# A change to a kernel

A Trainium2 kernel in raw Bass. Each change is traced through the code before it is run; then its result is given, and at the end why.

## The inputs

From the reference program:

~~~python
D_MODEL = 1024
BATCH = 1
SEQ = 512
DEPTH = 1
EPS = 1e-6
NEG_INF = -1e30
N_ATTN_HEADS = 8
ATTN_HEAD_DIM = 64
ATTN_V_DIM = 2 * ATTN_HEAD_DIM
QK_WIDTH = N_ATTN_HEADS * 2 * ATTN_HEAD_DIM
ATTN_WIDTH = N_ATTN_HEADS * ATTN_V_DIM
ROT_DIM = ATTN_HEAD_DIM // 4
ROPE_THETA = 500000.0
Q_BLOCK = 128
POOL_WINDOWS = (2, 4, 8, 16)
N_POOL_GROUPS = len(POOL_WINDOWS)
POOL_WIDTH = D_MODEL
POOL_GROUP_DIM = POOL_WIDTH // N_POOL_GROUPS
IN_WIDTH = 2 * QK_WIDTH + ATTN_WIDTH + POOL_WIDTH
N_BRANCHES = 2
N_MOD = 6
PEER_HEADS = 8
N_KEYS = 128
N_EXPERTS = N_KEYS * N_KEYS
PEER_QUERY_DIM = 256
PEER_HALF = PEER_QUERY_DIM // 2
PEER_TOPK = 16
PEER_TOKEN_BLOCK = 128
kernel_name = "hybrid_pool_diffattn_peer_block"
_drawn_inputs = setup_inputs
def setup_inputs(seed: int = 0) -> dict:
    key = jax.random.key(seed)
    ks = jax.random.split(key, 26)
    f32 = jnp.float32
    D, L = D_MODEL, DEPTH
    def nrm(k, shape, scale):
        return jax.random.normal(k, shape, f32) * scale
    return {
        'x': nrm(ks[0], (BATCH, SEQ, D), 1.0),
        'c': nrm(ks[1], (BATCH, D), 1.0),
        'positions': jax.random.randint(ks[2], (BATCH, 1), 0, 4096, jnp.int32) + jnp.arange(SEQ, dtype=jnp.int32)[None, :],
        'norm_mix_gain': 1.0 + nrm(ks[3], (L, D), 0.05),
        'norm_ffn_gain': 1.0 + nrm(ks[4], (L, D), 0.05),
        'w_ada': nrm(ks[5], (L, D, N_MOD * D), D ** -0.5),
        'b_ada': nrm(ks[6], (L, N_MOD * D), 0.02),
        'w_in': nrm(ks[7], (L, D, IN_WIDTH), D ** -0.5),
        'w_gate': nrm(ks[8], (L, D, N_BRANCHES * D), D ** -0.5),
        'b_gate': nrm(ks[9], (L, N_BRANCHES * D), 0.02),
        'pool_w': nrm(ks[10], (L, N_POOL_GROUPS, POOL_GROUP_DIM, POOL_GROUP_DIM), POOL_GROUP_DIM ** -0.5),
        'pool_scale': 1.0 + nrm(ks[11], (L, POOL_WIDTH), 0.1),
        'lambda_q1': nrm(ks[12], (L, ATTN_HEAD_DIM), 0.1),
        'lambda_k1': nrm(ks[13], (L, ATTN_HEAD_DIM), 0.1),
        'lambda_q2': nrm(ks[14], (L, ATTN_HEAD_DIM), 0.1),
        'lambda_k2': nrm(ks[15], (L, ATTN_HEAD_DIM), 0.1),
        'attn_subln_gain': 1.0 + nrm(ks[16], (L, ATTN_WIDTH), 0.05),
        'w_branch_pool': nrm(ks[17], (L, POOL_WIDTH, D), POOL_WIDTH ** -0.5),
        'w_branch_attn': nrm(ks[18], (L, ATTN_WIDTH, D), ATTN_WIDTH ** -0.5),
        'w_out': nrm(ks[19], (L, D, D), D ** -0.5),
        'peer_w_query': nrm(ks[20], (L, D, PEER_HEADS * PEER_QUERY_DIM), D ** -0.5),
        'peer_sub_keys': nrm(ks[21], (L, 2, N_KEYS, PEER_HALF), PEER_HALF ** -0.5),
        'peer_down': nrm(ks[22], (L, N_EXPERTS, D), D ** -0.5),
        'peer_up': nrm(ks[23], (L, N_EXPERTS, D), 0.3),
        'final_norm_gain': 1.0 + nrm(ks[24], (D,), 0.05),
    }
def setup_inputs(seed=0):
    import zlib
    import numpy as np
    out = dict(_drawn_inputs(seed))
    spreads = {}
    factors = {'b_gate': 8.0,
     'lambda_q1': 3.389,
     'lambda_q2': 8.0,
     'lambda_k2': 3.013,
     'attn_subln_gain': 3.405,
     'norm_ffn_gain': 3.048}
    for name, (base, spread) in spreads.items():
        noise = np.random.default_rng([zlib.crc32(name.encode()), seed]).standard_normal(out[name].shape)
        drawn = base * np.exp(spread * noise) if base else spread * noise
        out[name] = __import__('jax').numpy.asarray(drawn.astype(out[name].dtype))
    for name, factor in factors.items():
        out[name] = (out[name] * factor).astype(out[name].dtype)
    return out
~~~

## The kernel

This version passes the check below. Parts that the changes do not touch are left out, as marked.

~~~python
import concourse.bass as bass
from concourse import mybir
from contextlib import ExitStack
import itertools
import numpy as np
P = 128
D = 1024
S = 512
KT = D // P
TB = S // P
CH = 256
HEADS = 8
HD = 64
# ... lines 14 to 17 left out
PH = 8
# ... lines 19 to 21 left out
GB = 2
# ... lines 23 to 25 left out
RING = 4
# ... lines 27 to 32 left out
STEP_DOTS = 2
# ... lines 34 to 42 stand in the diff
MAGIC = 12582912.0
# ... lines 44 to 46 left out
C_W = 401 + 128
# ... lines 48 to 54 stand in the diff
        if s == "q":
            plan += [(t, c) for c in range(4) for t in ("q", "k", "v")]
        elif s not in ("k", "v"):
            plan += [(s, c) for c in range(n)]
    return plan
CHUNKS = chunk_plan()
FIRST = {s: CHUNKS.index((s, 0)) for s, _ in STAGES}
ADA_LATE = {("xp", 1): 1, ("xp", 2): 1, ("xp", 3): 1, ("branchP", 0): 1, ("branchP", 1): 1, ("branchP", 2): 1,
            ("branchP", 3): 2, ("gateB", 0): 2, ("gateB", 1): 2, ("gateB", 2): 2, ("gateB", 3): 2}
def stream_plan():
    order = [("ada", j, r) for j in range(2) for r in range(4)]
    late = [("ada", j, r) for j in range(2, 6) for r in range(4)]
    for n, item in enumerate(CHUNKS):
        order.append(("w", n))
        for _ in range(ADA_LATE.get(item, 0)):
            order.append(late.pop(0))
    assert not late
    return order
# ... lines 73 to 82 stand in the diff
UNITS = [(h, qb) for h in range(HEADS) for qb in range(TB)]
UNIT_AT = {12 * c + s: 8 * c + n for c in range(4) for n, s in enumerate(PAIR_SLOTS[c])}
TURN_AT = {12 * (c - 1) + s: 4 * c + r for c in range(4) for r, s in enumerate((4, 7, 10, 13))}
POST_AT = 47
# ... lines 87 to 90 left out
def quads_before(i):
# ... lines 92 to 119 stand in the diff
TILE_AT = {(k, i): n for n, (k, i, _) in enumerate(TILES)}
def bank_plan():
    banks, at = [], {"wide": 0, "woven": 0}
    for kind, _, _ in TILES:
# ... lines 124 to 126 left out
    before = [max((m for m in range(n) if banks[m] == banks[n]), default=None) for n in range(len(banks))]
# ... lines 128 to 131 left out
    who = TILES[n][2]
    return who, sum(1 for t in TILES[:n + 1] if t[2] == who)
def layer(nc, consts, chans, rows, xT_d, pos_d, subk_d, ada_d, wdram, downT, down, up, x1d, gated, out):
# ... lines 135 to 137 left out
    with ExitStack() as ctx:
        def sem(name):
            return ctx.enter_context(nc.semaphore(name))
# ... lines 141 to 143 left out
        def place(name, shape, dt, kb):
            lead = int(kb * 1024) - base
            with ExitStack() as tmp:
                if lead > 0:
                    tmp.enter_context(nc.sbuf_tensor(name + "_lead", [P, lead // 4], f32))
                t = tmp.enter_context(nc.sbuf_tensor(name, shape, dt))
            return t
        low = [0.25]
        def small(name, shape, dt=f32):
# ... lines 153 to 159 left out
        ones = small("ones", [P, P])
# ... lines 161 to 166 left out
        modc = small("modc", [P, 48])
        scaleA = small("scaleA", [P, KT])
        scaleF = small("scaleF", [P, KT])
        eps_t = small("eps_t", [P, 1])
        neglam = small("neglam", [P, 1])
        lamt = small("lamt", [P, 4])
# ... lines 173 to 185 left out
        whi = place("whi", [P, 2, KT, CH], f32r, 36)
        wlo = place("wlo", [P, 2, KT, CH], f32r, 52)
        hT_hi = place("hT_hi", [P, KT, S], f32r, 68)
        hT_lo = place("hT_lo", [P, KT, S], f32r, 84)
        xT = place("xT", [P, KT, S], f32, 100)
        r1_hi = place("r1_hi", [P, KT, S], f32r, 100)
        r1_lo = place("r1_lo", [P, KT, S], f32r, 116)
# ... lines 193 to 205 left out
        ya_hi = place("ya_hi", [P, KT, S], f32r, 132)
        ya_lo = place("ya_lo", [P, KT, S], f32r, 148)
# ... lines 208 to 210 left out
        sigB = place("sigB", [P, KT, S], f32, 148)
# ... lines 212 to 224 stand in the diff
        s_all = place("s_all", [P, PH, 2, 2, NKEYS], f32, 100)
        at = [116.0]
        def scratch(name, shape, dt=f32, upto=132):
# ... lines 228 to 259 left out
        x1stage = place("x1stage", [P, TB, D], f32, 180)
        x1tok = place("x1tok", [P, TB, D], f32, 12)
# ... lines 262 to 265 left out
        bank = ctx.enter_context(nc.psum_tensor("bank", [P, 8, S], f32))
# ... lines 267 to 269 left out
        xR_in = sem("xR_in")
# ... lines 271 to 273 left out
        hi_ready = sem("hi_ready")
        lo_ready = sem("lo_ready")
        tile_ready = sem("tile_ready")
        act_emptied = sem("act_emptied")
        dve_emptied = sem("dve_emptied")
# ... lines 279 to 282 left out
        ada_done = sem("ada_done")
# ... lines 284 to 290 stand in the diff
        sin_arg = sem("sin_arg")
# ... lines 292 to 308 left out
        sig_ready = sem("sig_ready")
        o_ready = sem("o_ready")
        x1sq_ready = sem("x1sq_ready")
        h2_ready = sem("h2_ready")
        s1_done = sem("s1_done")
# ... lines 314 to 320 stand in the diff
        idx_ready = sem("idx_ready")
# ... lines 322 to 324 left out
        stream_in = [sem(f"stream_in{n}") for n in range(RING)]
# ... lines 326 to 346 left out
        def wait_emptied(eng, kind, index):
            who, n = emptied(kind, index)
            eng.wait_ge(act_emptied if who == "act" else dve_emptied, n)
        def raw_arrived(eng, n):
# ... lines 351 to 359 stand in the diff
            sp.dma_start(chan[:, :], chans).then_inc(const_in, 16)
            sp.dma_start(xT[:, :, :], xT_d).then_inc(xT_in, 16)
            for n, item in enumerate(STREAM):
# ... lines 363 to 371 left out
                sp.dma_start(raw[:, n % RAW_SLOTS, :], src).then_inc(raw_in[n % RAW_SLOTS], 16)
                if n == 2:
# ... lines 374 to 391 stand in the diff
                src = downT[n] if n < ET else up[(n - ET) * P:(n - ET + 1) * P, :]
                sp.dma_start(stream[:, n % RING, :], src).then_inc(stream_in[n % RING], 16)
# ... lines 394 to 400 stand in the diff
                    sp.dma_start(gain_row[:, :], rows[:, 0:D]).then_inc(fin_in, 16)
            for tb in range(TB):
                sp.wait_ge(out_ready, tb + 1)
                sp.dma_start(out[(tb + GB) % TB], yrow[:, (tb + GB) % TB, :]).then_inc(out_stored, 16)
            sp.wait_ge(out_stored, 16 * TB)
        @block.tensor
        def _(pe):
# ... lines 408 to 414 left out
            def mean(rhs, b=6):
                for k in range(len(rhs)):
                    last = pe.matmul(bank[:, b, :], ones[:, :], rhs[k], start=(k == 0),
                                     stop=(k == len(rhs) - 1))
                last.then_inc(mean_ready, 1)
# ... lines 420 to 496 left out
            def woven(g):
# ... lines 498 to 505 left out
# ... lines 506 to 516 stand in the diff
                        last = pe.transpose(bank[:, BANK[t], j * P:(j + 1) * P],
                                            src[:, 4 * half + j, tb * P:(tb + 1) * P], ident)
                    last.then_inc(tile_ready, 1)
                    t += 1
                return t
            def score(t, u):
                c = u % 8
                free_bank(t)
                if u == 0:
                    pe.wait_ge(pos_in, 48)
                wait_emptied(pe, "queryB" if u >= 8 else "queryA", 2 * c + 1)
                for tb in range(2):
                    for m in range(2):
                        last = pe.matmul(bank[:, BANK[t], (2 * tb + m) * P:(2 * tb + m + 1) * P],
                                         q2T[:, c % 2, m, tb * P:(tb + 1) * P], subk[:, m, :],
                                         start=True, stop=True)
                last.then_inc(tile_ready, 1)
                return t + 1
            t = 0
# ... lines 536 to 545 stand in the diff
                            pe.wait_ge(ada_acc, 6)
# ... lines 547 to 571 stand in the diff
# ... lines 572 to 579 left out
                elif stage == "v":
                    for tb in range(TB):
# ... lines 582 to 587 left out
                        last.then_inc(tile_ready, 1)
                        t += 1
                else:
                    for m in range(2):
                        free_bank(t)
# ... lines 593 to 614 stand in the diff
# ... lines 615 to 663 left out
        def _(act):
            def whi_make(n):
                if n >= len(CHUNKS):
                    return
                raw_arrived(act, AT["w", n])
                if n >= 2:
                    w_done(act, n - 2)
                act.activation(whi[:, n % 2], raw_w(n), ACT.Copy).then_inc(hi_ready, 1)
            def tile(kind, i):
# ... lines 673 to 683 stand in the diff
            act.wait_ge(xT_in, 16)
# ... lines 685 to 691 stand in the diff
                act.activation(hT_hi[:, k, :], tmp1[:, k, :], ACT.Identity, bias=modc[:, k:k + 1])\
                   .then_inc(ahi_ready, 1)
# ... lines 694 to 777 left out
            def woven_end():
                for h in (HEADS - 2, HEADS - 1):
                    o_high(h)
                woven_tile("gateB", 7)
                act.drain()
                for m in range(2):
                    act.activation(sigB[:, 4 * m:4 * m + 4, :], sigB[:, 4 * m:4 * m + 4, :], ACT.Sigmoid)\
# ... lines 785 to 803 stand in the diff
                src = tile("score", u)
                if u >= 8:
                    act.wait_ge(s1_done, u - 7)
                act.activation(s_all[:, u % 8].rearrange("p a b c -> p (a b c)"), src, ACT.Copy)\
                   .then_inc(act_emptied, 1)
            for n, (stage, c) in enumerate(CHUNKS):
                if WOVEN <= n < WOVEN_END:
                    for j in range(4):
                        woven(4 * (n - WOVEN) - 12 + j)
# ... lines 813 to 819 stand in the diff
                    for m in range(2):
                        act.activation(xpT[:, 2 * c + m, PADW:], tile(stage, 2 * c + m), ACT.Copy)\
# ... lines 822 to 824 left out
                elif stage == "gateA":
                    for m in range(2):
# ... lines 827 to 829 left out
                        act.wait_ge(part_ready, 8 + i + 1)
                        act.activation(r1_hi[:, i, :], pool_y[:, i % 2, :], ACT.Copy).then_inc(ahi_ready, 1)
                elif stage == "pool":
                    for i in range(8):
# ... lines 834 to 872 stand in the diff
                dst = share[:, n, :] if n < GB else picked[:, n - GB, 2, :]
                act.activation(dst, dst, ACT.Exp).then_inc(exp_done, 1)
# ... lines 875 to 943 left out
        def _(dve):
# ... lines 945 to 968 left out
            def wlo_make(n):
# ... lines 970 to 972 left out
# ... lines 973 to 979 stand in the diff
                        dve.wait_ge(lo_ready, n)
                    wlo_make(n)
                    dve.drain()
                    dve.sem_inc(raw_free, 1)
                for _, j, r in itertools.takewhile(lambda item: item[0] == "ada", STREAM[AT["w", n] + 1:]):
                    if r == 0 and j == 3:
                        ada_finish(j - 1)
                    ada_chunk(j, r)
            def tile(kind, i):
                t = TILE_AT[kind, i]
                dve.wait_ge(tile_ready, t + 1)
                return bank[:, BANK[t], :]
            def inverse_root(n, dst=rms1[:, :]):
                dve.wait_ge(root_ready, n + 1)
                dve.reciprocal(dst, dst)
                dve.drain()
            def lo_part(dst, src, hi, count, scalar=None, op=ALU.add):
                dve.wait_ge(ahi_ready, count)
                if scalar is None:
                    ins = dve.tensor_tensor(dst, src, hi.bitcast(f32), ALU.subtract)
                else:
                    ins = dve.scalar_tensor_tensor(dst, src, scalar, hi.bitcast(f32), op, ALU.subtract)
                return ins.then_inc(alo_ready, 1)
# ... lines 1003 to 1017 left out
            for k in range(KT + 1):
                if k < KT:
                    dve.scalar_tensor_tensor(tmp1[:, k, :], xT[:, k, :], scaleA[:, k:k + 1], rms1[:, :],
# ... lines 1021 to 1027 stand in the diff
            dve.memset(pool_w[:, :, 0:PADW], 0.0)
            dve.drain()
            dve.sem_inc(pads, 1)
# ... lines 1031 to 1140 left out
            def woven(g):
# ... lines 1142 to 1155 left out
                    ada_finish(5)
# ... lines 1157 to 1162 stand in the diff
                        ada_finish(3)
# ... lines 1164 to 1167 left out
                    continue
# ... lines 1169 to 1175 stand in the diff
                if (stage, c) == ("xp", 1):
# ... lines 1177 to 1190 left out
                elif stage == "branchP":
                    for m in range(2):
                        i = 2 * c + m
                        src = tile(stage, i)
# ... lines 1195 to 1216 stand in the diff
                        for m in range(2):
                            src = tile("gaterow", m)
                            if m == 0:
# ... lines 1220 to 1253 stand in the diff
            def dots(count, upto=GB * P):
                for g in range(done[0], min(done[0] + count, upto)):
                    b, k, slot = g // P, g % P, down_slot[g]
                    dve.wait_ge(ring_in[slot], 16 * down_round[g])
                    dve.tensor_tensor_reduce(out=ring[slot][:, :], in0=ring[slot][:, :],
                                             in1=h2row[:, b, :], scale=1.0, scalar=0.0, op0=ALU.mult,
# ... lines 1260 to 1272 stand in the diff
                    credit[0] -= ROUTE_PER_DOT
                    dots(1, P)
# ... lines 1275 to 1303 left out
            def stage1(half, c, fill):
                wait_emptied(dve, "score", 8 * half + c)
                rows_ = [(tb, m) for tb in range(2) for m in range(2)]
                top16([top_v[:, tb, c, m] for tb, m in rows_], [top_i[:, tb, c, m] for tb, m in rows_],
                      [s_all[:, c, tb, m] for tb, m in rows_], fill)
                dve.sem_inc(s1_done, 1)
# ... lines 1310 to 1372 left out
            def softmax(n):
# ... lines 1374 to 1377 left out
                dve.reciprocal(expsum[:, n, :], expsum[:, n, :])
# ... lines 1379 to 1391 stand in the diff
                stage2(n, fill)
            dve.sem_inc(routes_done, 1)
# ... lines 1394 to 1465 left out
        def _(pool):
# ... lines 1467 to 1471 left out
            for n in POOL_CHUNKS:
# ... lines 1473 to 1475 left out
                pool.tensor_tensor(wlo[:, n % 2].rearrange("p a b -> p (a b)"),
                                   raw_w(n).rearrange("p a b -> p (a b)"),
                                   whi[:, n % 2].bitcast(f32).rearrange("p a b -> p (a b)"), ALU.subtract)\
# ... lines 1479 to 1489 stand in the diff
# ... lines 1490 to 1514 left out
def kernel(**inputs):
# ... lines 1516 to 1549 left out
    t = {k: nc.dram_tensor("in_" + k, v.shape, mybir.dt.from_np(v.dtype), kind="ExternalInput").ap()
         for k, v in arrays.items()}
# ... lines 1552 to 1558 stand in the diff
    return r.results[0]["out"].reshape(1, S, D)
~~~

## The check

Each version is built for the chip and then run in the instruction-level simulator with its race detector on. The run must end, and the outputs must be finite and agree with the reference within bounds. A version can fail by a data race, a semaphore race, a deadlock, NaN or inf, wrong values, a read of memory that it has not written, or a refusal by the build. The simulator fills memory that was never written with NaN and refuses most reads of bytes that still belong to an earlier tile.

## Change 1, to the kernel above

~~~diff
--- before.py
+++ after.py
@@ -34,9 +34,11 @@
 DOTS_PICK = 8
 LATE_DOTS = 205
 ROUTE_PER_WLO = 4.5
-POOLED = 10
+POOLED = 5
+OUT_FILL = (3.5, 5.0, 2.5)
 ROUTE_PER_DOT = 1.4
-HALF = {"queryA": 0, "queryB": 1}
+HALF = {"mixA": 0, "outA": 0, "mixB": 1, "queryA": 0, "outB": 1, "queryB": 1}
+QUERIES = {"queryA": 0, "queryB": 1}
 HT = S // 2
 NEG = -3.0e38
 MASKED = -1.0e30
@@ -48,7 +50,7 @@
 K_C, K_BADA, K_BGATE, K_PSCALE, K_GMIX, K_GFFN, K_SUBLN = 0, 8, 56, 72, 80, 88, 96
 K_W = 104
 STAGES = (("xp", 4), ("gateA", 4), ("pool", 1), ("branchP", 4), ("q", 4), ("k", 4), ("v", 4),
-          ("gateB", 4), ("branchA", 4), ("out", 4), ("queryA", 8), ("queryB", 8))
+          ("gateB", 4), ("mixA", 4), ("outA", 4), ("mixB", 4), ("queryA", 8), ("outB", 4), ("queryB", 8))
 def chunk_plan():
     plan = []
     for s, n in STAGES:
@@ -73,10 +75,10 @@
 STREAM = stream_plan()
 AT = {item: n for n, item in enumerate(STREAM)}
 RAW_SLOTS = 3
-POOL_CHUNKS = [0] + list(range(FIRST["queryA"], FIRST["queryA"] + POOLED))
+POOL_CHUNKS = [0, FIRST["mixB"] + 1] + list(range(FIRST["queryA"], FIRST["queryB"] + POOLED))
 POOL_ITEMS = [AT["w", n] for n in POOL_CHUNKS]
 WOVEN = FIRST["q"]
-WOVEN_END = FIRST["branchA"]
+WOVEN_END = FIRST["mixA"]
 SLOTS = range(-12, 4 * (WOVEN_END - WOVEN) - 12)
 PAIR_SLOTS = ((0, 1, 3, 4, 6, 7, 9, 10), (0, 1, 3, 4, 6, 7, 9, 10), (0, 1, 3, 4, 6, 7, 9, 10),
               (0, 1, 2, 3, 4, 5, 6, 7))
@@ -92,28 +94,28 @@
     return sum(1 for step in QUAD_STEP if step < i)
 def quads_at(i):
     return [q for q, step in enumerate(QUAD_STEP) if step == i]
-def score_before(s, c):
-    return (8 * HALF[s] + c - 1,)
+SCORE_AFTER = {("outB", 0): 7}
+SCORE_AFTER.update({(s, c): 8 * h + c - 1 for s, h in QUERIES.items() for c in range(1, PH)})
 def tile_plan():
     tiles = []
     for s, c in CHUNKS:
-        if (s, c) == ("out", 1):
+        if (s, c) == ("outA", 1):
             tiles += [("gaterow", n, "dve") for n in range(2)]
-        if (s, c) == ("out", 3):
-            tiles += [("x1tok", 2 * n, "act") for n in range(4)]
         if (s, c) == ("queryA", 1):
-            tiles += [("x1tok", 2 * n + 1, "act") for n in range(4)]
-        if (s, c) == ("queryA", 4):
+            tiles += [("x1tok", n, "act") for n in range(4)]
+        if (s, c) == ("queryA", 3):
             tiles += [("h2tok", n, "act") for n in range(2 * GB)]
+        if (s, c) == ("queryB", 0):
+            tiles += [("x1tok", n, "act") for n in range(4, 8)]
         if s == "pool":
             tiles += [(s, n, "dve") for n in range(8)]
         elif s == "v":
             tiles += [(s, c * TB + tb, "act") for tb in range(TB)]
         else:
-            who = "dve" if s in ("branchP", "branchA", "out") else "act"
+            who = "dve" if s in ("branchP", "mixA", "mixB", "outA", "outB") else "act"
             tiles += [(s, 2 * c + n, who) for n in range(2)]
-        if s in HALF and (s, c) != ("queryA", 0):
-            tiles.append(("score",) + score_before(s, c) + ("act",))
+        if (s, c) in SCORE_AFTER:
+            tiles.append(("score", SCORE_AFTER[s, c], "act"))
     tiles.append(("score", 15, "act"))
     return tiles
 TILES = tile_plan()
@@ -212,13 +214,14 @@
         tmp1 = place("tmp1", [P, KT, S], f32, 164)
         xpT = place("xpT", [P, KT, PADW + S], f32, 164)
         o_tok = place("o_tok", [P, TB, D], f32, 164)
-        xR = place("xR", [P, KT, S], f32, 164)
-        sq2 = place("sq2", [P, 2, S], f32, 164)
+        xR = [place(f"xR{h}", [P, KT, HT], f32, 172 - 8 * h) for h in range(2)]
+        sq2 = [place(f"sq2_{h}", [P, 2, HT], f32, 172 - 8 * h) for h in range(2)]
         mergedP = place("mergedP", [P, KT, S], f32, 181)
         acc_ada = place("acc_ada", [P, 2, D], f32, 197)
         rms1 = place("rms1", [P, S], f32, 205)
-        tmpo = place("tmpo", [P, KT, S], f32, 132)
-        x1T = place("x1T", [P, KT, S], f32, 132)
+        rms2 = place("rms2", [P, HT], f32, 203)
+        tmpo = [place(f"tmpo{h}", [P, KT, HT], f32, 140 - 8 * h) for h in range(2)]
+        x1T = [place(f"x1T{h}", [P, KT, HT], f32, 140 - 8 * h) for h in range(2)]
         h2T = place("h2T", [P, KT, S], f32, 148)
         q2T = place("q2T", [P, 2, 2, HT], f32, 176)
         wmat = place("wmat", [P, ET, DT], f32, 12)
@@ -284,7 +287,6 @@
         sq_ready = sem("sq_ready")
         mean_ready = sem("mean_ready")
         root_ready = sem("root_ready")
-        root_used = sem("root_used")
         part_ready = sem("part_ready")
         ahi_ready = sem("ahi_ready")
         alo_ready = sem("alo_ready")
@@ -314,7 +316,7 @@
         routes_done = sem("routes_done")
         qraw_free = sem("qraw_free")
         pads = sem("pads")
-        x1_stored = sem("x1_stored")
+        x1_stored = [sem("x1a_stored"), sem("x1b_stored")]
         gate_stored = sem("gate_stored")
         logit_ready = sem("logit_ready")
         exp_done = sem("exp_done")
@@ -351,9 +353,11 @@
             eng.wait_ge(raw_in[n % RAW_SLOTS], 16 * (n // RAW_SLOTS + 1))
         def raw_w(n):
             return raw[:, AT["w", n] % RAW_SLOTS, :].rearrange("p (k n) -> p k n", k=KT)
-        N_OP = dict(norm1=0, pooled=8, ya=16, o=24, merged=32, norm2=40)
-        QUERY = FIRST["queryA"]
-        N_MEAN = dict(norm1=0, norm2=1)
+        N_OP = dict(norm1=0, pooled=8, ya=16, o=24, mergedA=32)
+        HI_NORM2, HI_MERGED = (40, 56), (32, 48)
+        LO_NORM2 = (42, 56)
+        LO_MERGED = ([32 + i for i in range(KT)], [40 + i if i < 2 else 48 + i for i in range(KT)])
+        PART_MERGED, PART_NORM2 = (16, 32), (24, 40)
         @block.sync
         def _(sp):
             sp.dma_start(cst[:, :], consts).then_inc(const_in, 16)
@@ -374,18 +378,23 @@
                     sp.dma_start(pos_i[:, :], pos_d).then_inc(pos_in, 16)
                     sp.dma_start(subk[:, :, :], subk_d).then_inc(pos_in, 16)
                     sp.dma_start(lam_w[:, :, :], rows[:, 2 * D:2 * D + 4 * HD]).then_inc(pos_in, 16)
-                if item == ("w", FIRST["out"]):
+                if item == ("w", FIRST["outA"]):
                     sp.wait_ge(ada_done, 6)
                     sp.dma_start(bias_row[:, :], rows[:, D:2 * D]).then_inc(row_in, 16)
-                if item == ("w", QUERY + 4):
+                if item == ("w", FIRST["queryA"] + 1):
                     wait_emptied(sp, "gaterow", 1)
                     sp.dma_start(gated, bias_row[:, :]).then_inc(gate_stored, 16)
+                if item == ("w", FIRST["queryA"] + 7):
+                    wait_emptied(sp, "x1tok", 3)
+                    sp.dma_start(x1d[:, 0:2, :], x1stage[:, 0:2, :]).then_inc(x1_stored[0], 16)
+                if item == ("w", FIRST["queryB"] + 5):
                     wait_emptied(sp, "x1tok", 7)
-                    sp.dma_start(x1d, x1stage[:, :, :]).then_inc(x1_stored, 16)
-                if item == ("w", FIRST["branchA"] + 1):
+                    sp.dma_start(x1d[:, 2:4, :], x1stage[:, 2:4, :]).then_inc(x1_stored[1], 16)
+                if item == ("w", FIRST["mixA"] + 1):
                     sp.wait_ge(ahi_ready, N_OP["o"] + 8)
-                    sp.dma_start(xR[:, :, :], xT_d).then_inc(xR_in, 16)
-            sp.wait_ge(ahi_ready, N_OP["norm2"] + 2 * KT)
+                    for h in range(2):
+                        sp.dma_start(xR[h][:, :, :], xT_d[:, :, h * HT:(h + 1) * HT]).then_inc(xR_in, 16)
+            sp.wait_ge(ahi_ready, HI_NORM2[1] + KT)
             for n in range(2 * ET):
                 if n >= RING:
                     sp.wait_ge(tile_used, n - RING + 1)
@@ -394,7 +403,8 @@
                 if n == 2:
                     wait_emptied(sp, "score", 15)
                 if n == ET + 64:
-                    sp.wait_ge(x1_stored, 16)
+                    sp.wait_ge(x1_stored[0], 16)
+                    sp.wait_ge(x1_stored[1], 16)
                     sp.wait_ge(gate_stored, 16)
                     sp.dma_start(x1tok[:, :, :], x1d).then_inc(fin_in, 16)
                     sp.dma_start(gate_fin[:, :], gated).then_inc(fin_in, 16)
@@ -506,11 +516,12 @@
                 if POST_AT + 2 <= g:
                     for h in range(2):
                         o_columns(2 * (g - POST_AT - 2) + h)
-            def norm2_mean():
-                pe.wait_ge(x1sq_ready, 1)
-                mean([sq2[:, 0, :]])
-            def tokens_first(t, src, numbers):
-                for n in numbers:
+            def norm2_mean(h):
+                pe.wait_ge(x1sq_ready, h + 1)
+                pe.matmul(bank[:, 6, 0:HT], ones[:, :], sq2[h][:, 0, :], start=True, stop=True)\
+                  .then_inc(mean_ready, 1)
+            def tokens_first(t, src):
+                for n in range(4):
                     tb, half = n // 2, n % 2
                     free_bank(t)
                     for j in range(4):
@@ -536,10 +547,10 @@
             for n, (stage, c) in enumerate(CHUNKS):
                 if n in ada_before:
                     ada_columns(ada_before[n], sum(1 for g in UNIT_AT if g + PV_AFTER < 4 * (n - WOVEN) - 12))
-                if stage == "branchA" and c == 0:
+                if stage == "mixA" and c == 0:
                     for h in range(2 * (SLOTS[-1] - POST_AT - 1), HEADS):
                         o_columns(h)
-                if (stage, c) == ("out", 1):
+                if (stage, c) == ("outA", 1):
                     for m in range(2):
                         free_bank(t)
                         if m == 0:
@@ -547,25 +558,25 @@
                         pe.matmul(bank[:, BANK[t], :], ones[:, :], acc_ada[:, 1, m * S:(m + 1) * S],
                                   start=True, stop=True).then_inc(tile_ready, 1)
                         t += 1
-                if (stage, c) == ("out", 3):
-                    wait_emptied(pe, "out", 3)
-                    t = tokens_first(t, x1T, range(0, 8, 2))
-                if (stage, c) == ("queryA", 0):
-                    norm2_mean()
                 if (stage, c) == ("queryA", 1):
-                    t = tokens_first(t, x1T, range(1, 8, 2))
-                if (stage, c) == ("queryA", 4):
+                    t = tokens_first(t, x1T[0])
+                if (stage, c) == ("queryA", 3):
                     pe.wait_ge(h2_ready, KT)
-                    t = tokens_first(t, h2T, range(2 * GB))
+                    t = tokens_first(t, h2T)
+                if (stage, c) == ("queryB", 0):
+                    norm2_mean(1)
+                    t = tokens_first(t, x1T[1])
                 if c == 0:
-                    ready = {"pool": "pooled", "branchP": "ya",
-                             "out": "merged"}.get(stage)
+                    ready = {"pool": "pooled", "branchP": "ya"}.get(stage)
                     if ready:
                         pe.wait_ge(alo_ready, N_OP[ready] + 8)
+                    if stage == "outB":
+                        pe.wait_ge(alo_ready, LO_MERGED[1][KT - 1] + 1)
                 pe.wait_ge(hi_ready, n + 1)
                 pe.wait_ge(lo_ready, n + 1)
                 wh, wl = whi[:, n % 2], wlo[:, n % 2]
-                ah, al = {"pool": (r1_hi, r1_lo), "branchP": (ya_hi, ya_lo), "branchA": (r1_hi, r1_lo)}.get(stage, (hT_hi, hT_lo))
+                ah, al = {"pool": (r1_hi, r1_lo), "branchP": (ya_hi, ya_lo),
+                          "mixA": (r1_hi, r1_lo), "mixB": (r1_hi, r1_lo)}.get(stage, (hT_hi, hT_lo))
                 if stage == "pool":
                     for g in range(4):
                         for m in range(2):
@@ -593,22 +604,27 @@
                         for k in range(KT):
                             if WOVEN <= n < WOVEN_END and k % 4 == 0:
                                 woven(4 * (n - WOVEN) - 12 + 2 * m + k // 4)
-                            if stage == "branchA" and c == 0 and m == 0:
+                            first = c == 0 and m == 0
+                            if stage == "xp" and first:
+                                pe.wait_ge(alo_ready, N_OP["norm1"] + k + 1)
+                            if stage == "mixA" and first:
                                 pe.wait_ge(alo_ready, N_OP["o"] + k + 1)
-                            if stage == "xp" and c == 0 and m == 0:
-                                pe.wait_ge(alo_ready, N_OP["norm1"] + k + 1)
+                            if stage == "outA" and first:
+                                pe.wait_ge(alo_ready, LO_MERGED[0][k] + 1)
+                            if stage in QUERIES and first:
+                                pe.wait_ge(alo_ready, LO_NORM2[QUERIES[stage]] + k + 1)
                             toks = slice(0, S)
                             if stage in HALF:
                                 toks = slice(HALF[stage] * HT, (HALF[stage] + 1) * HT)
-                                if c == 0 and m == 0:
-                                    pe.wait_ge(alo_ready, N_OP["norm2"] + HALF[stage] * KT + k + 1)
                             last = mm3(bank[:, BANK[t], 0:toks.stop - toks.start], wh[:, k, m * P:(m + 1) * P],
                                        wl[:, k, m * P:(m + 1) * P], ah[:, k, toks], al[:, k, toks],
                                        k == 0, k == KT - 1)
                         last.then_inc(tile_ready, 1)
                         t += 1
-                    if stage in HALF and (stage, c) != ("queryA", 0):
-                        t = score(t, *score_before(stage, c))
+                        if (stage, c, m) == ("mixB", 0, 0):
+                            norm2_mean(0)
+                    if (stage, c) in SCORE_AFTER:
+                        t = score(t, SCORE_AFTER[stage, c])
             t = score(t, 15)
             def stream_tile(n):
                 pe.wait_ge(stream_in[n % RING], 16 * (n // RING + 1))
@@ -673,11 +689,9 @@
                 t = TILE_AT[kind, i]
                 act.wait_ge(tile_ready, t + 1)
                 return bank[:, BANK[t], :]
-            def root(n, scale):
+            def root(n, dst):
                 act.wait_ge(mean_ready, n + 1)
-                if n:
-                    act.wait_ge(root_used, 1)
-                act.activation(rms1[:, :], bank[:, 6, :], ACT.Sqrt, bias=eps_t[:, :], scale=scale)\
+                act.activation(dst, bank[:, 6, 0:dst.shape[1]], ACT.Sqrt, bias=eps_t[:, :], scale=1.0 / D)\
                    .then_inc(root_ready, 1)
             act.wait_ge(const_in, 32)
             act.activation(cact[:, :], chan[:, K_C:K_C + KT], ACT.Silu).then_inc(cact_ready, 1)
@@ -685,7 +699,7 @@
             for k in range(KT):
                 act.activation(sq1[:, k, :], xT[:, k, :], ACT.Square).then_inc(sq_ready, 1)
             act.wait_ge(ones_ready, 1)
-            root(0, 1.0 / D)
+            root(0, rms1[:, :])
             whi_make(0)
             for k in range(KT):
                 act.wait_ge(part_ready, k + 1)
@@ -785,19 +799,24 @@
                        .then_inc(sig_ready, 1)
             def x1_out(k):
                 src = tile("x1tok", k)
-                act.wait_ge(part_ready, 24)
+                act.wait_ge(part_ready, PART_MERGED[1] + KT)
                 act.activation(x1stage[:, k // 2, (k % 2) * S:(k % 2 + 1) * S], src, ACT.Copy)\
                    .then_inc(act_emptied, 1)
+            def merged_high(half, c):
+                for i in (2 * c, 2 * c + 1):
+                    act.wait_ge(part_ready, PART_MERGED[half] + i + 1)
+                    act.activation(hT_hi[:, i, half * HT:(half + 1) * HT], tmpo[half][:, i, :], ACT.Copy)\
+                       .then_inc(ahi_ready, 1)
             def h2_high(half):
                 toks = slice(half * HT, (half + 1) * HT)
                 for k in range(KT):
-                    act.wait_ge(part_ready, 24 + half * KT + k + 1)
+                    act.wait_ge(part_ready, PART_NORM2[half] + k + 1)
                     act.activation(hT_hi[:, k, toks], h2T[:, k, toks], ACT.Identity,
                                    bias=modc[:, 24 + k:25 + k]).then_inc(ahi_ready, 1)
             def h2_shift(half):
                 toks = slice(half * HT, (half + 1) * HT)
                 for k in range(KT):
-                    act.wait_ge(alo_ready, N_OP["norm2"] + half * KT + k + 1)
+                    act.wait_ge(alo_ready, LO_NORM2[half] + k + 1)
                     act.activation(h2T[:, k, toks], h2T[:, k, toks], ACT.Identity,
                                    bias=modc[:, 24 + k:25 + k]).then_inc(h2_ready, 1)
             def score_out(u):
@@ -813,7 +832,19 @@
                     continue
                 if n == WOVEN_END:
                     woven_end()
-                whi_make(n + 1)
+                if stage == "mixB" and c:
+                    if c == 1:
+                        h2_shift(0)
+                        whi_make(n + 3)
+                        merged_high(1, 1)
+                    elif c == 2:
+                        merged_high(1, 2)
+                    else:
+                        whi_make(n + 2)
+                        merged_high(1, 3)
+                    continue
+                if (stage, c) != ("queryA", 0):
+                    whi_make(n + 1)
                 if stage == "xp":
                     if c == 0:
                         act.wait_ge(pads, 1)
@@ -834,39 +865,44 @@
                         src = tile(stage, i)
                         act.activation(ya_hi[:, i, :], src, ACT.Identity, bias=0.0,
                                        scale=chan[:, K_PSCALE + i:K_PSCALE + i + 1]).then_inc(ahi_ready, 1)
-                elif stage == "branchA":
-                    for m in range(2):
-                        i = 2 * c + m
-                        act.wait_ge(part_ready, 16 + i + 1)
-                        act.activation(hT_hi[:, i, :], tmpo[:, i, :], ACT.Copy).then_inc(ahi_ready, 1)
-                elif stage == "out" and c == 3:
-                    for k in range(0, 8, 2):
+                elif stage == "mixA":
+                    merged_high(0, c)
+                elif (stage, c) == ("outA", 3):
+                    act.activation(lamt[:, 0:1], eps_t[:, :], ACT.Sqrt)
+                elif (stage, c) == ("mixB", 0):
+                    root(1, rms2[:, :])
+                    whi_make(n + 2)
+                    h2_high(0)
+                    merged_high(1, 0)
+                    whi_make(n + 3)
+                elif (stage, c) == ("outB", 0):
+                    score_out(7)
+                elif (stage, c) == ("outB", 3):
+                    act.activation(lamt[:, 0:1], eps_t[:, :], ACT.Sqrt)
+                    root(2, rms2[:, :])
+                    for k in range(4, 6):
                         x1_out(k)
-                    act.activation(lamt[:, 0:1], eps_t[:, :], ACT.Sqrt)
-                    root(N_MEAN["norm2"], 1.0 / D)
-                    h2_high(0)
-                elif stage in HALF:
+                    h2_high(1)
+                    for k in range(6, 8):
+                        x1_out(k)
+                elif stage in QUERIES:
+                    half = QUERIES[stage]
                     if (stage, c) == ("queryA", 1):
-                        for k in range(1, 8, 2):
+                        for k in range(4):
                             x1_out(k)
-                        h2_shift(0)
                     if (stage, c) == ("queryA", 3):
-                        h2_high(1)
-                    if (stage, c) == ("queryA", 5):
-                        h2_shift(1)
-                    if (stage, c) == ("queryA", 4):
                         for k in range(2 * GB):
-                            if k == 0:
-                                act.wait_ge(part_ready, 24 + 2 * KT)
                             act.activation(h2row[:, k // 2, (k % 2) * S:(k % 2 + 1) * S],
                                            tile("h2tok", k), ACT.Copy).then_inc(act_emptied, 1)
+                    if (stage, c) == ("queryB", 1):
+                        h2_shift(1)
                     for m in range(2):
-                        if c >= 2 or stage == "queryB":
-                            act.wait_ge(tile_ready, TILE_AT["score", 8 * HALF[stage] + c - 2] + 1)
+                        if c >= 2 or half:
+                            act.wait_ge(tile_ready, TILE_AT["score", 8 * half + c - 2] + 1)
                         act.activation(q2T[:, c % 2, m, :], tile(stage, 2 * c + m)[:, 0:HT], ACT.Copy)\
                            .then_inc(act_emptied, 1)
-                    if (stage, c) != ("queryA", 0):
-                        score_out(*score_before(stage, c))
+                    if (stage, c) in SCORE_AFTER:
+                        score_out(SCORE_AFTER[stage, c])
             score_out(15)
             def exponentials(n):
                 act.wait_ge(logit_ready, n + 1)
@@ -973,7 +1009,7 @@
                 dve.tensor_tensor(wlo[:, n % 2], raw_w(n), whi[:, n % 2].bitcast(f32), ALU.subtract)\
                    .then_inc(lo_ready, 1)
             def follow(n):
-                if QUERY <= n < QUERY + POOLED or n >= len(CHUNKS):
+                if n in POOL_CHUNKS[1:] or n >= len(CHUNKS):
                     return
                 if n not in POOL_CHUNKS:
                     if n - 1 in POOL_CHUNKS:
@@ -1021,7 +1057,6 @@
                                              ALU.mult, ALU.mult).then_inc(part_ready, 1)
                 if k:
                     lo_part(hT_lo[:, k - 1, :], tmp1[:, k - 1, :], hT_hi[:, k - 1, :], k, modc[:, k - 1:k])
-            dve.sem_inc(root_used, 1)
             follow(0)
             dve.drain()
             dve.memset(xpT[:, :, 0:PADW], 0.0)
@@ -1157,6 +1192,46 @@
                 if g > POST_AT + 1:
                     for h in range(2):
                         o_low(2 * (g - POST_AT - 2) + h)
+            def merge(half, c):
+                for i in (2 * c, 2 * c + 1):
+                    src = tile("mixB" if half else "mixA", i)[:, 0:HT]
+                    toks = slice(half * HT, (half + 1) * HT)
+                    if i % 4 == 0:
+                        dve.wait_ge(sig_ready, i // 4 + 1)
+                    dve.tensor_tensor(tmpo[half][:, i, :], src, sigB[:, i, toks], ALU.mult)\
+                       .then_inc(dve_emptied, 1)
+                    dve.drain()
+                    dve.tensor_tensor(tmpo[half][:, i, :], tmpo[half][:, i, :], mergedP[:, i, toks], ALU.add)\
+                       .then_inc(part_ready, 1)
+                    dve.drain()
+                for i in (2 * c, 2 * c + 1):
+                    toks = slice(half * HT, (half + 1) * HT)
+                    lo_part(hT_lo[:, i, toks], tmpo[half][:, i, :], hT_hi[:, i, toks], HI_MERGED[half] + i + 1)
+            def residual(half, c):
+                for i in (2 * c, 2 * c + 1):
+                    src = tile("outB" if half else "outA", i)[:, 0:HT]
+                    dve.scalar_tensor_tensor(x1T[half][:, i, :], src, modc[:, 16 + i:17 + i], xR[half][:, i, :],
+                                             ALU.mult, ALU.add).then_inc(dve_emptied, 1)
+                    dve.drain()
+                    dst = sq2[half][:, min(i, 1), :]
+                    dve.tensor_tensor(dst, x1T[half][:, i, :], x1T[half][:, i, :], ALU.mult)
+                    dve.drain()
+                    if i:
+                        dve.tensor_tensor(sq2[half][:, 0, :], sq2[half][:, 0, :], dst, ALU.add)
+                        dve.drain()
+                    if i == KT - 1:
+                        dve.sem_inc(x1sq_ready, 1)
+            def norm2_scale(half):
+                toks = slice(half * HT, (half + 1) * HT)
+                inverse_root(half + 1, rms2[:, :])
+                for k in range(KT):
+                    dve.scalar_tensor_tensor(h2T[:, k, toks], x1T[half][:, k, :], scaleF[:, k:k + 1],
+                                             rms2[:, :], ALU.mult, ALU.mult).then_inc(part_ready, 1)
+            def norm2_low(half):
+                toks = slice(half * HT, (half + 1) * HT)
+                for k in range(KT):
+                    lo_part(hT_lo[:, k, toks], h2T[:, k, toks], hT_hi[:, k, toks],
+                            HI_NORM2[half] + k + 1, modc[:, 24 + k:25 + k])
             for n, (stage, c) in enumerate(CHUNKS):
                 if WOVEN <= n < WOVEN_END:
                     if n == WOVEN:
@@ -1169,7 +1244,7 @@
                 if n == WOVEN_END:
                     for h in (HEADS - 2, HEADS - 1):
                         o_low(h)
-                if n < QUERY:
+                if n < FIRST["mixB"]:
                     follow(n + 1)
                 if (stage, c) == ("xp", 0):
                     rope_angle(0)
@@ -1195,22 +1270,11 @@
                         wait_emptied(dve, "gateA", i)
                         dve.tensor_tensor(mergedP[:, i, :], src, mergedP[:, i, :], ALU.mult)\
                            .then_inc(dve_emptied, 1)
-                elif stage == "branchA":
-                    for m in range(2):
-                        i = 2 * c + m
-                        src = tile(stage, i)
-                        if i % 4 == 0:
-                            dve.wait_ge(sig_ready, i // 4 + 1)
-                        dve.tensor_tensor(tmpo[:, i, :], src, sigB[:, i, :], ALU.mult)\
-                           .then_inc(dve_emptied, 1)
-                        dve.drain()
-                        dve.tensor_tensor(tmpo[:, i, :], tmpo[:, i, :], mergedP[:, i, :], ALU.add)\
-                           .then_inc(part_ready, 1)
-                        dve.drain()
-                        lo_part(hT_lo[:, i, :], tmpo[:, i, :], hT_hi[:, i, :], 32 + i + 1)
-                elif stage == "out":
+                elif stage == "mixA":
+                    merge(0, c)
+                elif stage == "outA":
                     if c == 0:
-                        dve.wait_ge(xR_in, 16)
+                        dve.wait_ge(xR_in, 32)
                         dve.scalar_tensor_tensor(scaleF[:, :], modc[:, 32:40], 1.0,
                                                  chan[:, K_GFFN:K_GFFN + KT], ALU.add, ALU.mult)
                     if c == 1:
@@ -1220,34 +1284,17 @@
                                 dve.wait_ge(row_in, 16)
                             dve.tensor_tensor(bias_row[:, m * S:(m + 1) * S], src, bias_row[:, m * S:(m + 1) * S],
                                               ALU.add).then_inc(dve_emptied, 1)
-                    for m in range(2):
-                        i = 2 * c + m
-                        src = tile(stage, i)
-                        dve.scalar_tensor_tensor(x1T[:, i, :], src, modc[:, 16 + i:17 + i], xR[:, i, :],
-                                                 ALU.mult, ALU.add).then_inc(dve_emptied, 1)
-                        dve.drain()
-                        dst = sq2[:, min(i, 1), :]
-                        dve.tensor_tensor(dst, x1T[:, i, :], x1T[:, i, :], ALU.mult)
-                        dve.drain()
-                        if i:
-                            dve.tensor_tensor(sq2[:, 0, :], sq2[:, 0, :], dst, ALU.add)
-                            dve.drain()
-                        if i == KT - 1:
-                            dve.sem_inc(x1sq_ready, 1)
-            def norm2(half):
-                toks = slice(half * HT, (half + 1) * HT)
-                if half == 0:
-                    dve.wait_ge(root_ready, N_MEAN["norm2"] + 1)
-                dve.reciprocal(rms1[:, toks], rms1[:, toks])
-                dve.drain()
-                for k in range(KT):
-                    dve.scalar_tensor_tensor(h2T[:, k, toks], x1T[:, k, toks], scaleF[:, k:k + 1],
-                                             rms1[:, toks], ALU.mult, ALU.mult).then_inc(part_ready, 1)
-                for k in range(KT):
-                    lo_part(hT_lo[:, k, toks], h2T[:, k, toks], hT_hi[:, k, toks],
-                            N_OP["norm2"] + half * KT + k + 1, modc[:, 24 + k:25 + k])
-            norm2(0)
-            norm2(1)
+                    residual(0, c)
+                elif (stage, c) == ("mixB", 0):
+                    norm2_scale(0)
+                    follow(n + 2)
+                    merge(1, 0)
+                    norm2_low(0)
+                    follow(n + 3)
+                elif stage == "mixB":
+                    merge(1, c)
+                elif stage == "queryA":
+                    break
             iota = cst[:, C_IOTA:C_IOTA + P]
             grid = [P, PH, TOPK, TOPK]
             done = [0]
@@ -1260,13 +1307,34 @@
                                              op1=ALU.add, accum_out=pre[:, b, k:k + 1]).then_inc(dot_done, 1)
                     done[0] = g + 1
             credit = [0.0]
-            split = [QUERY + POOLED, 0.0]
+            split = [FIRST["queryB"] + POOLED, 0.0]
+            outs = [2, 0.0]
             def fill_lows(us):
                 split[1] += us
                 if split[1] >= ROUTE_PER_WLO and split[0] < len(CHUNKS):
                     follow(split[0])
                     split[0] += 1
                     split[1] = 0.0
+            def out_step():
+                if outs[0] < 4:
+                    residual(1, outs[0])
+                else:
+                    norm2_scale(1)
+                    norm2_low(1)
+                outs[0] += 1
+                outs[1] = 0.0
+            def fill_outs(us):
+                if outs[0] > 4:
+                    fill_lows(us)
+                    return
+                outs[1] += us
+                if outs[1] >= OUT_FILL[outs[0] - 2]:
+                    out_step()
+            def fill_mixed(us):
+                if split[0] < len(CHUNKS):
+                    fill_lows(us)
+                else:
+                    fill(us)
             def fill(us):
                 credit[0] += us
                 while credit[0] >= ROUTE_PER_DOT:
@@ -1379,13 +1447,18 @@
                 dve.drain()
                 return dve.tensor_tensor(expo, expo, expsum[:, n, :].unsqueeze(2).broadcast_to([P, PH, TOPK]),
                                          ALU.mult)
-            for c in range(PH):
+            for c in range(PH - 1):
                 stage1(0, c, nothing)
-            stage2(0, fill_lows)
+            residual(1, 0)
+            stage1(0, PH - 1, nothing)
+            residual(1, 1)
+            stage2(0, fill_outs)
+            while outs[0] <= 4:
+                out_step()
+            stage2(1, fill_mixed)
             while split[0] < len(CHUNKS):
                 follow(split[0])
                 split[0] += 1
-            stage2(1, fill)
             for c in range(PH):
                 stage1(1, c, fill)
             for n in range(GB, TB):
@@ -1479,11 +1552,12 @@
                     .then_inc(lo_ready, 1)
                 pool.drain()
                 pool.sem_inc(qraw_free, 1)
-            pool.wait_ge(x1_stored, 16)
             for g in range(GB * P):
                 b, k = g // P, g % P
                 if k == 0:
                     pool.wait_ge(idx_ready, b + 1)
+                if g < RING:
+                    pool.wait_ge(x1_stored[g // 2], 16)
                 if down_prior[g] is not None:
                     pool.wait_ge(dot_done, down_prior[g] + 1)
                 elif down_slot[g] >= RING:
@@ -1552,7 +1626,8 @@
     gated = nc.dram_tensor("gated", (P, D), mybir.dt.float32, kind="Internal").ap()
     x1d = nc.dram_tensor("x1d", (P, TB, D), mybir.dt.float32, kind="Internal").ap()
     out = nc.dram_tensor("out", (TB, P, D), mybir.dt.float32, kind="ExternalOutput").ap()
-    wdram = {s: t["w_query" if s in HALF else "w_" + s] for s, _ in STAGES}
+    shared = {"mixA": "branchA", "mixB": "branchA", "outA": "out", "outB": "out", "queryA": "query", "queryB": "query"}
+    wdram = {s: t["w_" + shared.get(s, s)] for s, _ in STAGES}
     layer(nc, t["consts"], t["chans"], t["rows"], t["xT"], t["pos"], t["subk"], t["ada"], wdram,
           t["downT"], t["down"], t["up"], x1d, gated, out)
     r = run_bass_kernel_spmd(nc, [{"in_" + k: v for k, v in arrays.items()}], core_ids=[0])
~~~

### Trace

1. Hunks in order.
 - Constants: `POOLED` 5, `OUT_FILL`, `HALF` widened, `QUERIES` new.
 - `STAGES`: branchA and out split into mixA, outA, mixB and outB.
 - `POOL_CHUNKS` gains one mixB chunk; `WOVEN_END` is renamed.
 - `SCORE_AFTER` and the tile plan (x1tok, h2tok, gaterow, score).
 - Placements: `xR`, `sq2`, `tmpo`, `x1T` split by half; `rms2` at 203.
 - Semaphores: `root_used` removed, `x1_stored` doubled; new count tables.
 - SP: xR, gated and x1d DMAs moved or split.
 - PE: means, transposes, waits and operands by stage.
 - ACT: roots, whi order, merged and h2 work.
 - DVE: follow, merge, residual, norm2 and fillers.
 - Pool: x1_stored waits. Host: `wdram` names.

2. Chunk numbers: branchP 9-12, woven 13-28, mixA 29-32, outA 33-36, mixB 37-40, queryA 41-48, outB 49-52, queryB 53-60. `POOL_CHUNKS` is 0, 38, 41..57. DVE makes the lows up to 37, then 39 and 40 (`follow(n + 2)`, `follow(n + 3)`), then 58, 59, 60 from `split`. Each chunk has one maker.

3. Is every hi made, in order? ACT at 36 makes 37. At 37 it makes 38, 39, 40; at 38 (c=1) `whi_make(n + 3)` makes 41; at 40 `whi_make(n + 2)` makes 42. At 41 none is made; at 42 it makes 43. The order is complete without repeats.

4. ahi counts. mixA gives 33..40, `h2_high(0)` 41..48, `merged_high(1, ...)` 49..56, `h2_high(1)` 57..64. `HI_MERGED = (32, 48)` and `HI_NORM2 = (40, 56)` match, and SP waits for 64.

5. alo counts. `merge(0)` gives 33..40, `merge(1,0)` 41, 42, `norm2_low(0)` 43..50, `merge(1,1..3)` 51..56, `norm2_low(1)` 57..64. `LO_MERGED[1]` is 40, 41, 50..55 and `LO_NORM2` is 42, 56: equal. part_ready: 17..24, 25..32, 33..40, 41..48 against (16,32) and (24,40): equal.

6. Does mixB chunk 37 lock? PE writes tile m=0, then `norm2_mean(0)` needs x1sq_ready 1 from `residual(0,3)`. ACT made hi 38, then `root(1)`. DVE scales, then `follow(39)` waits lo_ready 39: Pool's 38 needs hi 38, already made. hi 39 needs PE done with 37, which depends on nothing later. ACT then runs `h2_high(0)` and `merged_high(1,0)`, fed by DVE's scale and `merge(1,0)`. hi 40 needs PE through 38, whose hi and lo exist. No cycle.

7. Chunk 38: ACT runs `h2_shift(0)` (alo 43..50), then `whi_make(41)`, needing PE through 39, before `merged_high(1,1)`. Could DVE hold PE's banks while waiting for ahi? `merge` empties both tiles before its second loop calls `lo_part`, so the tiles of 38 are free. PE at 39 has hi 40 and lo 40. At chunk 40 `whi_make(42)` needs PE through 40, and DVE has emptied the tiles of 39 likewise. Closed.

8. Could Pool's increment for 38 overtake DVE's for 37? Pool's waits before its subtraction are in lines left out, as are the raw-slot waits of SP. DVE's side is printed: `if n - 1 in POOL_CHUNKS` followed by a wait for `lo_ready, n`, covering 39 and 58. No fault is shown.

9. Overlay of h2T on sigB (both 148, same shape). `norm2_scale(0)` writes columns 0..255 of each k; `merge(1, c)` later reads sigB at `toks` 256..511. The columns are disjoint, and `merge(0)` finished with the lower ones. `norm2_scale(1)` runs after the last merge.

10. tmpo0 and x1T0 occupy 140..148, tmpo1 and x1T1 132..140. `residual(0)` starts after `merge(0,3)`, whose lo parts waited for ACT's copies. `residual(1,0)` starts after `merge(1,3)` likewise. hT halves: mixed half 0 is overwritten by `h2_high(0)` only after the root, hence after PE passed outA. Half 1 holds the merge through outB; `h2_high(1)` follows mean 3, which PE issues at chunk 53. The Trainium skill states that matmuls complete in program order.

11. xR0 is at 172..180, sq2_0 at 172..174. For i=0 the residual reads `xR[half][:, 0]`, drains, then writes sq2[0]; for i=1 it reads xR[1] first. Later i write neither unread xR row. q2T at 176..180 is written at queryA, after norm2 half 0. xR1 at 164..172 does not meet q2T. `xR_in` gets 2 x 16, and DVE waits 32.

12. rms2 covers 203..204 inside acc_ada[:,1] (201..205). The gaterow matmuls read it at (outA,1); `root(1)` waits for mean_ready 2 from a later matmul, so the read is over. `root(2)` follows h2_high(0), which saw part_ready 32, so the earlier readers finished. bank 6: mean 3 waits x1sq_ready 2 from DVE, which had waited root_ready 2.

13. h2row: the old wait `24 + 2 * KT` disappears. The placement of h2row is left out. ACT has passed part_ready 32 (x1T0 read) and x1tok 0..3, so the space of x1T0 would be safe, while x1T1 would not. The printed lines do not show an overlap with x1T1.

14. ACT tile order against `TILES`: (queryA,1) x1tok 0..3, query, score 0; (queryA,3) h2tok, query, score 2; (outB,0) score 7; then x1tok 4..7, queryB 0, 1. ACT drains exactly these. `x1_out` waits for part_ready 40, the last read of mergedP (181..197) beneath x1stage. x1tok 4..7 come from `x1T[1]`, two token blocks, into x1stage rows 2, 3: right.

15. q2T: queryB c=0 waits for score 6 (slot 0), c=1 for score 7 (slot 1). `score(7)` after outB 0 reads slot 1 before that. s_all at 100 replaces r1_hi only after mixB, since its first score comes later on PE.

16. DVE tail: stage1 0..6, `residual(1,0)`, stage1 7, which needs ACT's score_out(7) at chunk 49; PE gets there without outB 1 being emptied. Then residual 1 to 3 and `norm2_scale(1)`, needing ACT root(2) at 52, needing PE's mean at 53, needing only residual 3. `norm2_low(1)` needs h2_high(1), after x1_out(4), (5), whose transposes PE has issued. `OUT_FILL[outs[0] - 2]` has indexes 0..2 only. `fill_mixed` starts dots only after all lows.

17. SP item 48 waits for x1tok 3 (chunk 42) and item 58 for x1tok 7 (ACT chunk 52); neither depends on raw 58. The later stream therefore also follows all x1tok transposes. The two x1_stored semaphores cover disjoint pairs; Pool waits [0] for g 0, 1 and [1] for g 2, 3. The x1d reload waits for both.

18. Host names: `t["w_" + shared.get(s, s)]` gives w_branchA, w_out, w_query, the names used before. mixA and mixB both take r1 and half columns; DVE reads `[:, 0:HT]`, what PE wrote.

19. No fault found. The riskiest access is h2T written over sigB while half 1 is unread; `toks = slice(half * HT, (half + 1) * HT)` closes it. What remains is the unseen placement of h2row and Pool's hidden waits. A pass is expected.

Verdict before the run: it passes the check (chance of passing: 82 in 100).

### Result

The version passed the check. It also gave the right result on a Trainium2 chip.

## Why change 1 passed

A near version failed with a data race:

~~~text
RaceCondition: Single-core race (core 0)
WRITE(whi) without proper synchronization with prior op READ(whi) which is DVE instruction #532, but this WRITE is only synchronized with DVE instructions through #531.
Prior Instruction I-11238 : DVE TensorTensor wait:S[hi_ready]>=41 out=[dt.float32r@wlo_set:[[4096, 128], [1, 2048]]] in=[dt.float32@raw_set+2048:[[6144, 128], [1, 2048]], dt.float32@whi_set:[[4096, 128], [1, 2048]]] op=AluOpType.subtract  update:S[lo_ready]++1
[cut]
~~~

From that version to this one:

~~~diff
--- before.py
+++ after.py
@@ -836,5 +836,5 @@
                     if c == 1:
                         h2_shift(0)
-                        whi_make(n + 2)
+                        whi_make(n + 3)
                         merged_high(1, 1)
                     elif c == 2:
~~~

The weak place is the reuse of the two `whi` slots, because ACT makes the high parts of mixB ahead by an irregular step. At chunk 37 it makes 38, 39 and 40. At chunk 38 `whi_make(n + 3)` makes 41, and at chunk 40 `whi_make(n + 2)` makes 42.

Chunk 41 goes to slot 1, whose earlier content is 39. `w_done(act, n - 2)` waits for PE to finish 39, and PE began 39 only after `pe.wait_ge(lo_ready, n + 1)`. So the subtraction that read slot 1 is over. The body of `w_done` is left out; its PE meaning is taken from its use.

The near version had `whi_make(n + 2)` at chunk 38, which makes 40 a second time in slot 0. Its `w_done` covers 38 only. The message names a DVE subtraction with `hi_ready` >= 41, which is `wlo` of chunk 40 from `follow(n + 3)`. DVE issues it right after `norm2_low(0)`. ACT had just run `h2_shift(0)`, which waits for alo 50, the last increment there. That is likely DVE #531, one short of #532.

The rule comes from the code and the message: a rewrite of `whi` needs a wait that covers the low-part reader of that slot.

The trace in hindsight. The forecast was right. Step 3 decided it: it lists the high parts as 38, 39, 40, then 41, then 42, "complete without repeats", and a repeat is exactly the near version's fault. Steps 6 and 7 add the PE waits, but no step says that the DVE or Pool subtraction also reads `whi` and is covered through `lo_ready`. The last step named sigB under h2T as the riskiest access.

Step 8 rested on Pool's left-out waits and step 13 on the left-out placement of h2row; steps 6 and 7 used `w_done`, whose body is left out. The pass settles these doubts for the checker, and the chip run gave the right result.

To carry over. When a change makes operand slots ahead of the loop by varying offsets, list the chunk number of each make call in order, and check that each rewrite waits for the low-part reader of that slot as well as for the matmul.
